# A change to a kernel

A Trainium2 kernel in Tile. Each change is traced through the code before it is run; then its result is given, and at the end why.

## The inputs

From the reference program:

~~~python
D_MODEL = 1024
BATCH = 1
SEQ = 2048
DEPTH = 1
DEC_BATCH = 8
DEC_SEQ = 16
PAST_LEN = 1024
CHUNK = 64
MIX_WIDTH = D_MODEL
RET_WIDTH = MIX_WIDTH // 2
RET_HEADS = 4
RET_HEAD_DIM = RET_WIDTH // RET_HEADS
SSM_WIDTH = MIX_WIDTH - RET_WIDTH
SSM_GROUP = 16
SSM_GROUPS = SSM_WIDTH // SSM_GROUP
SSM_STATE = 64
IN_WIDTH = 4 * RET_WIDTH + 2 * SSM_WIDTH
ROPE_BASE = 10000.0
EPS = 1e-6
DT_MIN = 1e-3
DT_MAX = 1e-1
LAMBDA_RE_MAX = -1e-4
kernel_name = "retnet_s5_parallel_heads_stream_step"
_first_inputs = setup_inputs
_narrow_inputs = setup_inputs
~~~

The reference program's inputs, by name, type and shape:

~~~text
x_prompt: float32 [1, 2048, 1024]
x_sample: float32 [8, 16, 1024]
state_ret: float32 [1, 8, 4, 128, 128]
state_ssm_re: float32 [1, 8, 32, 64]
state_ssm_im: float32 [1, 8, 32, 64]
norm_g: float32 [1, 1024]
w_in: float32 [1, 1024, 3072]
ret_norm_g: float32 [1, 4, 128]
ssm_lambda_re: float32 [1, 32, 64]
ssm_lambda_im: float32 [1, 32, 64]
ssm_log_step: float32 [1, 32]
ssm_b_re: float32 [1, 32, 64, 16]
ssm_b_im: float32 [1, 32, 64, 16]
ssm_c_re: float32 [1, 32, 16, 64]
ssm_c_im: float32 [1, 32, 16, 64]
ssm_d: float32 [1, 512]
w_glu: float32 [1, 512, 512]
b_glu: float32 [1, 512]
w_out: float32 [1, 1024, 1024]
final_norm_g: float32 [1024]
~~~

## The kernel

This version passes the check below. Parts that the changes do not touch are left out, as marked.

~~~python
import math
from contextlib import ExitStack
import numpy as np
import concourse.bass as bass
import concourse.tile as tile
from concourse import mybir
from concourse._compat import with_exitstack
F32 = mybir.dt.float32
F32R = mybir.dt.float32r
BF16 = mybir.dt.bfloat16
F16 = mybir.dt.float16
I32 = mybir.dt.int32
AF = mybir.ActivationFunctionType
OP = mybir.AluOpType
PSUM = bass.MemoryType.PSUM
DRAM = bass.MemoryType.DRAM
D = 1024
NK = 8
NH = 4
EPS = 1e-6
NCOL = 281
CW = 128 * 2 + 24 + NCOL + 16
HS = 1024.0
GAM = [1.0 - 2.0 ** (-5.0 - h) for h in range(NH)]
def host_constants():
# ... lines 26 to 33 left out
        sc = 128.0 ** -0.5
# ... lines 35 to 47 left out
    pos = np.concatenate([np.arange(2048), np.tile(1024 + np.arange(16), 8)]).astype(np.float32)
# ... lines 49 to 52 left out
def kernel_body(ctx: ExitStack, tc: tile.TileContext, eye, cst, rot, x_prompt, x_sample, state_ret,
# ... lines 54 to 59 left out
    V = nc.vector
    G = nc.gpsimd
    mm = nc.tensor.matmul
    tr = nc.tensor.transpose
    def dap(t, off, ap):
        return bass.AP(tensor=t.tensor, offset=t.offset + off, ap=ap)
    def pool(name, bufs=1, st=ctx, **kw):
        return st.enter_context(tc.tile_pool(name=name, bufs=bufs, **kw))
    def right(name, st):
        return pool(name, st=st, side="right", reuse_waits="tile")
    dr = pool("dr", space=DRAM)
    ps = pool("ps", space=PSUM)
    per = pool("per")
    ctx.enter_context(tc.manual_schedule())
    def pbank(tag, name):
        return ps.tile([128, 512], F32, tag=tag, name=name, bufs=2 if tag in ("pj", "aux") else 1)
    ud = dr.tile([512, 8, NCOL], F32, name="ud")
    gd = dr.tile([512, 8, NCOL], F32, name="gd")
    yd = dr.tile([512, 8, 280], F32, name="yd")
    od = dr.tile([17, 128, NH, 2, 128], F16, name="od")
    td = dr.tile([32, 128, 128], F32, name="td")
    wd = dr.tile([16, 128, 4, 128], F32, name="wd")
    C = per.tile([128, CW], F32, name="C")
    ident = per.tile([128, 128], F32, name="ident")
# ... lines 84 to 87 left out
    half_ = per.tile([128, 3], F32, name="half_")
# ... lines 89 to 94 left out
    gcol = per.tile([128, 20], F32, name="gcol")
    ones = per.tile([128, 128], F32, name="ones")
    V.memset(ones, 1.0)
    ngT, rgT, bgT = gcol[:, 0:8], gcol[:, 8:12], gcol[:, 12:16]
    ng2 = per.tile([128, 8], F32, name="ng2")
    ex = per.tile([128, 64], F32, name="ex")
    EX, egc, hwg = ex[:, 0:8].bitcast(I32), ex[:, 8:9].bitcast(I32), ex[:, 9:10].bitcast(I32)
    alc, alz, syc, tsc, icc = ex[:, 16:20], ex[:, 20:21], ex[:, 21:22], ex[:, 22:23], ex[:, 23:24]
    YS = per.tile([128, 16], F32, name="YS")
    def xrow(t):
        src = x_prompt if t < 16 else x_sample
        return dap(src, (t * 128 * D) if t < 16 else 0, [[D, 128], [1, D]])
    def orow(t):
        src = y_prompt if t < 16 else y_sample
        return dap(src, (t * 128 * D) if t < 16 else 0, [[D, 128], [1, D]])
    def rsqrt_col(out, ss, eb, tmp):
        G.tensor_tensor(tmp, ss, eb, OP.add)
        G.tensor_tensor(out, tmp, nhalf, OP.pow)
    class Hn:
        def __init__(self, t):
            self.t = t
        def load(self):
            self.x = R(self.t).rearrange("p k l n -> p (k l n)").bitcast(F32)
            dma(self.x, xrow(self.t))
        def stat(self):
            s = xp.tile([128, 4], F32, tag="xs", name="xs", bufs=3)
            self.s = s
            j = Sst.rearrange("p h a e -> p (h a e)").bitcast(BF16)
            act(j, self.x, AF.Square, scale=1.0 / (32.0 * HS), accum_out=s[:, 0:1])
            rsqrt_col(s[:, 2:3], s[:, 0:1], epsh, s[:, 1:2])
        def norm(self):
            V.tensor_scalar(self.x, self.x, self.s[:, 2:3], None, OP.mult)
        def half(self, q, bank="aux"):
            p = pbank(bank, "hnps")
            for j in range(4):
                k = 4 * q + j
                tr(p[:, j * 128:(j + 1) * 128], self.x[:, k * 128:(k + 1) * 128], ident)
            rt = R(self.t)
            hh = rt[:, 4 * q:4 * q + 4, 0, :]
            pv = p.rearrange("p (k n) -> p k n", k=4)
            act(hh, pv, AF.Copy)
            V.tensor_tensor(rt[:, 4 * q:4 * q + 4, 1, :], pv, hh, OP.subtract)
    wr = pool("wr", bufs=3)
    nraw = [0]
    def rawtile():
        nraw[0] += 1
        i = (nraw[0] - 1) % 8
        pl = wr if i < 3 else wr2
        return pl.tile([128, 512], F32, tag="raw", name="raw")
    class Ws:
        def __init__(self, src, dst, scale, group):
            self.src, self.dst, self.scale, self.group = src, dst, scale, group
        def load(self):
            self.raw = rawtile()
            o = self.raw
            if len(self.src.ap) == 3:
                o = o.rearrange("p (a b) -> p a b", b=128)
            dma(o, self.src)
        def split(self):
            d = self.t = self.dst()
            sc = self.group.gs[:, self.scale:self.scale + 1]
            act(d[:, 0, :], self.raw, AF.Copy, scale=sc)
            V.scalar_tensor_tensor(d[:, 1, :], self.raw, sc, d[:, 0, :], op0=OP.mult, op1=OP.subtract)
    def square(raw, a, vec):
        j = wr.tile([128, 512], BF16, tag="wv" if vec else "wj", name="wj", bufs=1)
        if vec:
            V.scalar_tensor_tensor(j, raw, 1.0, raw, op0=OP.mult, op1=OP.mult, accum_out=a)
        else:
            act(j, raw, AF.Square, accum_out=a)
    class Group:
        def __init__(self, srcs, h_=None, dst=None, norm=True):
            self.n, self.norm = len(srcs), norm
            self.ws = [Ws(src, dst(k) if dst else wtile, k if norm else 0, self) for k, src in enumerate(srcs)]
            self.h = h_
            self.gs = None
        def square(self, k, vec=False):
            if self.gs is None:
                self.c = per.tile([128, 32], F32, tag="gc", name="gc", bufs=2)
                self.gs, self.ss = self.c[:, 0:8], self.c[:, 8:16]
            square(self.ws[k].raw, self.ss[:, k:k + 1], vec)
        def pre(self):
            if self.norm:
                V.tensor_tensor(self.ss, self.ss, ng2, OP.mult)
        def mat(self, bank="sc"):
            self.p = pbank(bank, "nps")
            mm(self.p[:, 0:self.n], ones, self.ss[:, 0:self.n], start=True, stop=True)
        def fin(self):
            c = self.c
# ... lines 183 to 199 left out
            self.vs = per.tile([128, 4], F32, tag="hv", name="hv", bufs=2)
# ... lines 201 to 203 left out
        def scale(self, bank="sc"):
            self.pre()
            self.mat(bank)
            self.fin()
    def pump(gen, n=1):
        for _ in range(n):
            if next(gen, None) is None:
                return
# ... lines 212 to 216 left out
    EB = pt_.tile([128, 16, 2, 32], F32, name="EB")
    EA = pt_.tile([128, 16, 2, 9], F32, name="EA")
    h0 = pt_.tile([128, 2, 128], F32, name="h0")
    R8 = pt_.tile([128, 16], F32, name="R8")
    finp = pt_.tile([128, 2, 16], F32, name="finp")
    fins = pt_.tile([128, 2, 8, 16], F32, name="fins")
    R1a = right("hna", ctx).tile([128, 9, NK, 2, 128], F16, name="R1a")
    ring = pool("ring", bufs=16, side="right")
    rots = right("rots", ctx).tile([128, 17, 128], F32, name="rots")
    tp = right("tp", ctx)
    wr2 = pool("wr2", bufs=5, side="right")
    R1b = right("hnb", stR).tile([128, 8, NK, 2, 128], F16, name="R1b")
    def R(t):
        return R1a[:, t] if t < 9 else R1b[:, t - 9]
    stP = ctx.enter_context(ExitStack())
    zf = pool("setup", st=stP).tile([128, 8112], F32, name="zf")
    class Carve:
        def __init__(self):
            self.off, self.named = 0, {}
        def __call__(self, name, shape, bufs=1, share=None):
# ... lines 237 to 256 left out
    wtile = lambda: ring.tile([128, 2, 512], F16, tag="w", name="w")
    chunks = [((0, 1), 0), ((2, 3), 33), ((4, 5), 65), ((6, 7, 8), 97), ((9, 10, 11, 12), 145), ((13, 14, 15, 16), 209)]
    hns = {t: Hn(t) for t in range(17)}
    def ug_group(gate):
        return Group([dap(w_in, k * 128 * 3072 + (2560 if gate else 2048), [[3072, 128], [1, 512]]) for k in range(NK)])
    def head_group(h_):
        return Group([dap(w_in, k * 128 * 3072 + h_ * 128, [[3072, 128], [512, 4], [1, 128]]) for k in range(NK)], h_)
    gu = ug_group(False)
    wu = gu.ws
    smalls = sa("smalls", [32, 4, 128], share="wt")
    Sst = tp.tile([128, 2, 2, 128], F32, name="Sst", bufs=1)
# ... lines 268 to 283 left out
    def warm_up(n, w):
        for _ in range(n):
            mm(pw[:, 0:128], w, w, start=True, stop=True)
    warm_up(13, warm)
    def idle(n):
        for _ in range(n):
            yield 1
# ... lines 291 to 308 left out
    def s5_setup():
# ... lines 310 to 315 left out
        Z = sa("Z", [128, 12, 16])
        nz = [0]
        def z():
            nz[0] += 1
            return Z[:, nz[0] - 1, :]
# ... lines 321 to 337 left out
        WS = sa("WS", [128, 6, 192], share="ws")
        def exp_(out, x, n):
            M = 12582912.0 + 127.0
# ... lines 341 to 353 left out
        def powers(T, k):
            n = 1
            while n < k:
                e = min(2 * n, k)
                V.tensor_scalar(T[:, n:e, :], T[:, 0:e - n, :], 2.0 ** n, None, OP.mult)
                n = e
        dt = z()
        TH = sa("TH", [128, 12, 16])
        MG = sa("MG", [128, 4, 16])
# ... lines 363 to 370 left out
        CS = sa("CS", [128, 2, 12, 16])
# ... lines 372 to 415 left out
            def s(i):
                v = w[:, i, :n]
                if len(shape) == 3:
                    v = v.rearrange("p (a b) -> p a b", a=shape[1])
                return v
# ... lines 421 to 428 left out
        PW = sa("PW", [128, 2, 9, 16])
# ... lines 430 to 463 left out
        for b4 in range(8):
# ... lines 465 to 489 left out
            V.tensor_tensor(wt[:, 0], wt[:, 0], tw[:, 0, :, 0:8], OP.subtract)
            V.tensor_tensor(wt[:, 1], wt[:, 1], tw[:, 1, :, 0:8], OP.add)
            yield 1
            for r in range(2):
                for e in range(2):
                    dma(dap(wd, g0 * 65536 + r * 64 * 512 + (2 + e) * 128, [[512, 64], [65536, 2], [1, 128]]),
                        ct[e * 64:(e + 1) * 64, r, :, 1:9, :].rearrange("p q t c -> p q (t c)"))
            yield from idle(4)
            kp = pbank("aux", "kps")
            for q in range(2):
                g = g0 + q
                for r in range(2):
                    mm(kp[32 * q:32 * q + 32, 0:128], Bd[:, r, g, :], ct[:, r, q, 0:8, :].rearrange("p t c -> p (t c)"),
                       start=r == 0, stop=r == 1)
            ka = sa("ka", [64, 240], 2, share="ws")
            if b4 < 2:
                G.memset(ka[:, 0:112], 0.0)
            act(ka[:, 112:240], kp[:64, 0:128], AF.Copy)
            V.scalar_tensor_tensor(ka[:, 112:128], diag16, DT[:, b4:b4 + 1], ka[:, 112:128], op0=OP.mult, op1=OP.add)
            yield 1
            src = ka[:, 112:240]
            dma(dap(td, 32 * g0 * 128, [[128, 64], [65536, 8], [1, 128]]),
                bass.AP(tensor=src.tensor, offset=src.offset, ap=[src.ap[0], [-16, 8], [1, 128]]))
            for q in range(2):
                g = g0 + q
                pw_ = pbank("aux", "wps")
                for r in range(2):
                    tr(pw_[:, r * 128:(r + 1) * 128], wt[:, r, q].rearrange("p s c -> p (s c)"), ident)
                wst = sa("wst", [128, 2, 2, 64], 2)
                act(wst.rearrange("p e r n -> p r e n"), pw_[:, 0:256].rearrange("p (r e n) -> p r e n", r=2, e=2), AF.Copy)
                dma(dap(wd, g * 65536, [[512, 128], [1, 256]]), wst.rearrange("p e r n -> p (e r n)"))
                yield 1
        for E, nmax, i0 in ((EB, 32, 3), (EA, 8, 8)):
            V.memset(E[:, :, 0, 0:1], 1.0)
            V.memset(E[:, :, 1, 0:1], 0.0)
            n, i = 1, i0
            while n <= nmax:
                if n < E.shape[3]:
                    for r in range(2):
                        V.tensor_copy(E[:, :, r, n], CS[:, r, i, :])
                if 1 < n < nmax:
                    sh = [128, 16, n - 1]
                    ub = [CS[:, r, i, :, None].to_broadcast(sh) for r in range(2)]
                    yield from cmul(E[:, :, 0, n + 1:2 * n], E[:, :, 1, n + 1:2 * n], E[:, :, 0, 1:n], E[:, :, 1, 1:n], ub[0], ub[1], sh)
                yield 1
                n, i = 2 * n, i + 1
    s5_loads()
    dma(C, cst)
    setup = s5_setup()
    p = pbank("st", "smps")
    tr(p[:, 0:8], smalls[0:8, 0, :], ident[:8, :8])
    hns[0].stat()
    gu.square(0)
    hns[0].norm()
    gu.square(2, True)
    gu.square(1)
    V.tensor_copy(ngT, p[:, 0:8])
    V.tensor_tensor(ng2, ngT, ngT, OP.mult)
    hns[0].half(0, "aux")
    gu.square(3, True)
    hns[0].half(1, "tr")
    warm_up(20, ones)
    hns[1].stat()
    gu.square(4)
    gu.square(5, True)
    hns[1].norm()
    gu.square(6)
    gu.square(7, True)
    gu.scale()
    hns[1].half(0, "aux")
    wu[0].split()
    hns[1].half(1, "tr")
    wu[1].split()
    def rest_smalls():
        p = pbank("st", "smps")
        tr(p[:, 0:4], smalls[0:4, 1, :], ident[:4, :4])
        tr(p[:, 4:8], smalls[0:4, 2, :], ident[:4, :4])
        tr(p[:64, 8:16], smalls[0:8, 3, 0:64], ident[:8, :8])
        V.tensor_copy(rgT, p[:, 0:4])
        V.tensor_scalar(bgT, p[:, 4:8], 0.5, None, OP.mult)
        V.tensor_copy(DT, p[:64, 8:16])
    DT = sa("DT", [64, 8])
    pend_store = []
    def flush_store(keep=0):
        while len(pend_store) > keep:
            pend_store.pop(0)()
    xh = [None]
    def ubuf(ci, cb, gate):
        if gate or ci % 2:
            return ubp.tile([128, 576], F32, tag="ub", name="ub", bufs=4)
        if cb % 2 == 0:
            xh[0] = xp.tile([128, D], F32, tag="x", name="xu", bufs=2)
        return xh[0][:, 512 * (cb % 2):512 * (cb % 2) + 512]
    def evac(ci, cb, grp, gate, pj):
        ts, i0 = chunks[ci]
        nt = len(ts)
        npr, o = nt * 16, 0
        W = nt * 16 + (1 if i0 == 0 else 0)
        if 16 in ts:
            npr, W = 48, 72
        elif i0 == 0:
            o = 1
        ub = ubuf(ci, cb, gate)[:, 0:W * 8].rearrange("p (s j) -> p s j", s=8)
        dst = gd if gate else ud
        if gate:
            ev = lambda o_, i_: act(o_, i_, AF.Silu, scale=grp.inv)
        elif cb % 2:
            ev = lambda o_, i_: act(o_, i_, AF.Copy, scale=grp.inv)
        else:
            ev = lambda o_, i_: V.tensor_scalar(o_, i_, grp.inv, None, OP.mult)
        if i0 == 0:
            V.memset(ub[:, :, 0:1], 0.0)
        if 16 in ts:
            V.memset(ub[:, :, 48:72].rearrange("p s (b h) -> p s b h", h=3)[:, :, :, 0:1], 0.0)
        ev(ub[:, :, o:o + npr].rearrange("p s j -> p j s"), pj[:, :npr * 8].rearrange("p (j s) -> p j s", s=8))
        if 16 in ts:
            for hf in range(2):
                ev(ub[:, :, 49 + hf:49 + hf + 22:3].rearrange("p s b -> p b s"),
                   pj[:, 384:512].rearrange("p (b h s) -> p b h s", h=2, s=8)[:, :, hf, :])
        pend_store.append(lambda: dma(dap(dst, cb * 128 * 8 * NCOL + i0, [[8 * NCOL, 128], [NCOL, 8], [1, W]]), ub))
    def ug_mm(o, w, k, cb, t0, nt):
        rr, q = (R1a, t0) if t0 < 9 else (R1b, t0 - 9)
        hh = rr[:, q:q + nt, k, 0, :]
        hl = rr[:, q:q + nt, k, 1, :]
        c = slice(cb * 128, (cb + 1) * 128)
        ov = o[:, :nt * 128].rearrange("p (t n) -> p t n", t=nt)
        mm(ov, w[:, 0, c], hh, start=k == 0, stop=False)
        mm(ov, w[:, 0, c], hl, start=False, stop=False)
        mm(ov, w[:, 1, c], hh, start=False, stop=k == NK - 1)
    class Step:
        def __init__(self, h_, t, grp):
            self.h, self.t, self.grp, self.ws = h_, t, grp, grp.ws
        def proj(self, k):
            if k == 0:
                self.pj = pbank("pj", "pj")
            rt = R(self.t)
            hh, hl = rt[:, k, 0, :], rt[:, k, 1, :]
            w = self.ws[k].t
            mm(self.pj, hh, w[:, 0, :], start=k == 0, stop=False)
            mm(self.pj, hh, w[:, 1, :], start=False, stop=False)
            mm(self.pj, hl, w[:, 0, :], start=False, stop=k == NK - 1)
        def r0(self):
            h_, t = self.h, self.t
            pj = self.pj
            ct = rots[:, t, 0:64]
            st_ = rots[:, t, 64:128]
            inv, vs = self.grp.inv, self.grp.vs
            A = tp.tile([128, 2, 2, 64], F32, tag="A", name="A", bufs=1)
            Pm = tp.tile([128, 2, 2, 64], F32, tag="Pm", name="Pm", bufs=1)
            for o, c in ((Pm, st_), (A, ct)):
                V.scalar_tensor_tensor(o.rearrange("p q a d -> p (q a) d"), pj[:, 0:256].rearrange("p (q d) -> p q d", q=4),
                                       inv, c[:, None, :].to_broadcast([128, 4, 64]), op0=OP.mult, op1=OP.mult)
            self.rot = tp.tile([128, 2, 2, 64], F32, name="rot", bufs=3)
            for a in range(2):
                G.tensor_tensor(self.rot[:, :, a, :], A[:, :, a, :], Pm[:, :, 1 - a, :], OP.add if a else OP.subtract)
            self.vt = tp.tile([128, 128], F32, name="vt", bufs=2)
            i = 0 if t < 16 else 1
            act(self.vt, pj[:, 256:384], AF.Copy, scale=vs[:, i:i + 1])
            if t == 16:
                self.v2 = tp.tile([128, 2, 128], F32, name="v2", bufs=1)
                act(self.v2[:, 0, :], pj[:, 256:384], AF.Copy, scale=vs[:, 2:3])
                act(self.v2[:, 1, :], pj[:, 256:384], AF.Copy, scale=vs[:, 3:4])
            self.gg = tp.tile([128, 128], F32, name="gg", bufs=3)
            act(self.gg, pj[:, 384:512], AF.Silu, scale=inv)
        def r1(self):
            p = pbank("tr", "qkps")
            for q in range(2):
                tr(p[:, q * 128:(q + 1) * 128], self.rot[:, q].rearrange("p a d -> p (a d)"), ident)
            self.qkT = tp.tile([128, 2, 128], F32, name="qkT", bufs=2)
            act(self.qkT, p[:, 0:256].rearrange("p (q n) -> p q n", q=2), AF.Copy)
        def r1s(self):
            self.qm = tp.tile([128, 2, 128], F32, tag="Pm", name="qm", bufs=1)
            G.memset(self.qm, 0.0)
            for a in range(2):
                o, i = (z.rearrange("p (g b j) -> p g b j", g=4, b=2)[:, :, a, :] for z in (self.qm[:, a, :], self.qkT[:, 0, :]))
                act(o, i, AF.Copy)
        def r2(self):
            p = pbank("sc", "scps")
            mm(p[:, 0:128], self.qkT[:, 1, :], self.qkT[:, 0, :], start=True, stop=True)
            self.sm = tp.tile([128, 128], F32, tag="sm", name="sm", bufs=1)
            L = 128 if self.t < 16 else 16
            V.scalar_tensor_tensor(self.sm, p[:, 0:128], float(GAM[self.h] ** -L), cmask if self.t < 16 else smask,
                                   op0=OP.mult, op1=OP.mult)
        def stats(self, o):
            h_ = self.h
            s = tp.tile([128, 4], F32, name="ss", bufs=2)
            j = tp.tile([128, 128], BF16, name="sj", bufs=1)
            act(j, o, AF.Square, scale=128.0 ** -0.5, accum_out=s[:, 0:1])
            rsqrt_col(s[:, 2:3], s[:, 0:1], (ebp if self.t < 16 else ebs)[:, h_:h_ + 1], s[:, 1:2])
            self.on = tp.tile([128, 128], F32, name="on", bufs=1)
            V.scalar_tensor_tensor(self.on, o, s[:, 2:3], self.gg, op0=OP.mult, op1=OP.mult)
        def r3(self):
            h_, t = self.h, self.t
            po = pbank("o", "ops")[:, 0:128]
            pst = pbank("st", "stps")[:, 0:128]
            S0, S1 = Sst[:, h_ % 2, t % 2, :], Sst[:, h_ % 2, (t + 1) % 2, :]
            kr = self.rot[:, 1].rearrange("p a d -> p (a d)")
            if t > 0:
                mm(po, self.qkT[:, 0, :], S0, start=True, stop=False)
            mm(pst, kr, self.vt, start=True, stop=True)
            mm(po, self.sm, self.vt, start=t == 0, stop=True)
            if t > 0:
                V.scalar_tensor_tensor(S1, S0, float(GAM[h_] ** 128), pst, op0=OP.mult, op1=OP.add)
            else:
                V.tensor_copy(S1, pst)
            if t == 15:
                dma(dap(rs_prompt, h_ * 16384, [[128, 128], [1, 128]]), S1)
            self.stats(po)
        def r3s_load(self):
            self.Sb = tp.tile([128, 8, 128], F32, tag="Sb", name="Sb", bufs=1)
            dma(self.Sb, dap(state_ret, self.h * 16384, [[128, 128], [65536, 8], [1, 128]]))
        def r3s(self):
            h_ = self.h
            Sb = self.Sb
            po = pbank("o", "ops")
            mm(po[:, 0:128], self.sm, self.vt, start=True, stop=False)
            for b in range(2):
                for g in range(4):
                    r = slice(32 * g, 32 * g + 32)
                    mm(po[r, 0:128], self.qm[:, b, r], Sb[:, 2 * g + b, :], start=False, stop=b == 1)
            self.stats(po[:, 0:128])
        def states(self):
            Sb = self.Sb
            kr = self.rot[:, 1].rearrange("p a d -> p (a d)")
            pq = [pbank(b, "sst")[:, 0:256] for b in ("o", "st", "sc", "tr")]
            for q in range(4):
                r = slice(32 * q, 32 * q + 32)
                mm(pq[q], kr[r, :], self.v2[r].rearrange("p a e -> p (a e)"), start=True, stop=True)
            for q in range(4):
                sv = Sb[:, 2 * q:2 * q + 2, :]
                V.scalar_tensor_tensor(sv, sv, float(GAM[self.h] ** 16), pq[q].rearrange("p (b e) -> p b e", b=2),
                                       op0=OP.mult, op1=OP.add)
            dma(dap(rs_sample, self.h * 16384, [[128, 128], [65536, 8], [1, 128]]), Sb)
        def r4(self):
            a = alc[:, self.h:self.h + 1]
            oh = self.oh = tp.tile([128, 2, 128], F16, name="oh", bufs=2)
            act(oh[:, 0, :], self.on, AF.Copy, scale=a)
            V.scalar_tensor_tensor(oh[:, 1, :], self.on, a, oh[:, 0, :], op0=OP.mult, op1=OP.subtract)
        def st(self):
            dma(dap(od, self.t * 131072 + self.h * 256, [[1024, 128], [1, 256]]), self.oh.rearrange("p l n -> p (l n)"))
    stream, hooks = [], {}
    def hook(i, f):
        hooks.setdefault(max(int(i), 0), []).append(f)
    groups = []
    def add_group(grp, first, last):
        groups.append((grp, first, last))
    def add_ug(gate, grp):
        ws = grp.ws
        first = len(stream)
        for ci, (ts, _) in enumerate(chunks):
            t0, nt = ts[0], len(ts)
            if ci == 0 and not gate:
                banks = {}
                def slot(k, t0=t0, nt=nt, banks=banks):
                    if k == 0:
                        for cb, q in enumerate(("pj", "pj", "sc", "o")):
                            banks[cb] = pbank(q, "ups")
                    for cb in range(4):
                        ug_mm(banks[cb], ws[k].t, k, cb, t0, nt)
                for k in range(NK):
                    stream.append(lambda k=k, slot=slot: slot(k))
                for cb in range(4):
                    hook(len(stream) - 1, lambda cb=cb, ci=ci, banks=banks: evac(ci, cb, grp, gate, banks[cb]))
                hook(len(stream) + 3, flush_store)
                continue
            for cb in range(4):
                cur = {}
                def slot(k, cb=cb, t0=t0, nt=nt, cur=cur):
                    if k == 0:
                        cur[0] = pbank("pj", "ups")
                    ug_mm(cur[0], ws[k].t, k, cb, t0, nt)
                for k in range(NK):
                    stream.append(lambda k=k, slot=slot: slot(k))
                hook(len(stream) - 1, lambda cb=cb, ci=ci, cur=cur: evac(ci, cb, grp, gate, cur[0]))
                hook(len(stream) + 4, flush_store)
        add_group(grp, first, len(stream) - NK)
    seq = []
    def add_head(h_, tiles):
        grp = head_group(h_)
        first = len(stream)
        for t in tiles:
            st_ = Step(h_, t, grp)
            st_.at = len(stream)
            seq.append(st_)
            for k in range(NK):
                stream.append(lambda k=k, st_=st_: st_.proj(k))
        add_group(grp, first, len(stream) - NK)
    add_ug(False, gu)
    order = list(range(9)) + [16] + list(range(9, 16))
    add_head(0, order)
    add_ug(True, ug_group(True))
    for h_ in range(1, NH):
        add_head(h_, order)
    G0 = len(stream)
    SP0 = 290
    C1 = SP0 + 14
    PER = 34
    for s in seq:
        n = s.at
        hook(n + 7, s.r0)
        hook(n + 15, s.r1)
        hook(n + 18, s.r2)
        if s.t < 16:
            hook(n + 23, s.r3)
            hook(n + 28, s.r4)
            hook(n + 32, s.st)
        else:
            hook(n, s.r3s_load)
            hook(n + 16, s.r1s)
            hook(n + 22, s.r3s)
            hook(n + 28, s.states)
            hook(n + 30, s.r4)
            hook(n + 33, s.st)
    def prep(t, i, lat, gap=2):
        hn = hns[t]
        hook(i, hn.stat)
        hook(i + 4, hn.norm)
        hook(i + lat, lambda: hn.half(0))
        hook(i + lat + gap, lambda: hn.half(1))
    for k in range(2, NK):
        hook((0, 0, 1, 2, 3, 4)[k - 2], wu[k].split)
    for t, i, j in ((2, 0, 4), (3, 2, 6)):
        hook(i, hns[t].stat)
        hook(i + 1, hns[t].norm)
        hook(j, lambda t=t: hns[t].half(0))
        hook(j, lambda t=t: hns[t].half(1))
    hook(9, rest_smalls)
    for t, i, lat in ((4, 7, 10), (5, 12, 14), (6, 24, 22), (7, 32, 20), (8, 40, 20),
                      (9, 50, 18), (10, 58, 18), (11, 66, 18), (12, 76, 16), (13, 86, 20), (14, 96, 18), (15, 104, 18), (16, 112, 16)):
        prep(t, i, lat)
    for t, i in zip(range(9, 17), (12, 18, 25, 32, 42, 52, 62, 70)):
        hook(i, hns[t].load)
    for i in range(5):
        t, n = 4 * i, 1 if i == 4 else 4
        hook(64 + 14 * i, lambda t=t, n=n: dma(rots[:, t:t + n, :], dap(rot, t * 16384, [[128, 128], [16384, n], [1, 128]])))
    sp = [None]
    def s5(name, shape, dt=F32, bufs=1):
        return sp[0].tile(shape, dt, tag=name, name=name, bufs=bufs)
    class S5:
        def __init__(self, g):
            self.g = g
        def load_v(self):
            g = self.g
            x = xp.tile([128, D], F32, tag="x", name="uraw", bufs=2)
            self.ur = x[:, 0:2 * NCOL].rearrange("p (e n) -> p e n", e=2)
            self.vr = x[:, 2 * NCOL:2 * NCOL + 256].rearrange("p (e n) -> p e n", e=2)
            dma(self.vr, dap(wd, g * 65536, [[512, 128], [128, 2], [1, 128]]))
            for e in range(2):
                dma(self.ur[:, e, :], dap(ud, (2 * g + e) * 16 * 8 * NCOL, [[NCOL, 8], [8 * NCOL, 16], [1, NCOL]]))
        def load_y(self):
            g = self.g
            x = xp.tile([128, D], F32, tag="x", name="craw", bufs=2)
            self.cr = x[:, 0:512].rearrange("p (k n) -> p k n", k=4)
            dma(self.cr[:, 2:4, :], dap(wd, g * 65536 + 256, [[512, 128], [128, 2], [1, 128]]))
            for e in range(2):
                dma(self.cr[:, e, :], dap(td, (2 * g + e) * 2048, [[65536, 8], [128, 16], [1, 128]]))
        def split_u(self, l):
            if l == 0:
                self.U = s5("U5", [128, 2, 2, NCOL], F32R, 2)
                act(self.U[:, 0], self.ur, AF.Copy)
            else:
                V.tensor_tensor(self.U[:, 1], self.ur, self.U[:, 0].bitcast(F32), OP.subtract)
        def split_v(self, l):
            if l == 0:
                self.wv = s5("wv", [128, 2, 2, 128], F32R)
                act(self.wv[:, 0], self.vr, AF.Copy)
            else:
                V.tensor_tensor(self.wv[:, 1], self.vr, self.wv[:, 0].bitcast(F32), OP.subtract)
        def split_c(self, l):
            if l == 0:
                self.wc = s5("wc", [128, 2, 4, 128], F32R)
                act(self.wc[:, 0], self.cr, AF.Copy)
            else:
                V.tensor_tensor(self.wc[:, 1], self.cr, self.wc[:, 0].bitcast(F32), OP.subtract)
        def split_h(self, l):
            H, g = self.H, self.g
            if l == 0:
                self.hl = s5("hl", [128, 2, 2, NCOL], F32R)
                act(self.hl[:, 0], H, AF.Copy)
                G.tensor_copy(finp[:, :, g:g + 1], H[:, :, 256:257])
                for e in range(2):
                    G.tensor_copy(fins[:, e, :, g:g + 1], H[:, e, 259:281:3, None])
            else:
                V.tensor_tensor(self.hl[:, 1], H, self.hl[:, 0].bitcast(F32), OP.subtract)
        def tables(self, i):
            g = self.g
            if i == 0:
                self.E = s5("E5", [128, 2, NCOL])
                self.te = s5("gw", [128, 2, 280])
            E = self.E
            sh = [128, 8, 32]
            a = [EA[:, g, r, 0:8, None].to_broadcast(sh) for r in range(2)]
            b = [EB[:, g, r, None, :].to_broadcast(sh) for r in range(2)]
            tv = [self.te[:, r, 0:256].rearrange("p (a b) -> p a b", a=8) for r in range(2)]
            ev = [E[:, r, 0:256].rearrange("p (a b) -> p a b", a=8) for r in range(2)]
            if i == 0:
                V.tensor_tensor(ev[0], a[0], b[0], OP.mult)
                G.tensor_tensor(tv[0], a[1], b[1], OP.mult)
            elif i == 1:
                V.tensor_tensor(ev[1], a[0], b[1], OP.mult)
                G.tensor_tensor(tv[1], a[1], b[0], OP.mult)
            elif i == 2:
                V.tensor_tensor(ev[0], ev[0], tv[0], OP.subtract)
            elif i == 3:
                V.tensor_tensor(ev[1], ev[1], tv[1], OP.add)
                self.Rm = s5("Rm", [128, NCOL])
                V.tensor_scalar(self.Rm, scanm, R8[:, g:g + 1], None, OP.mult)
            else:
                G.tensor_copy(E[:, :, 256:257], EA[:, g, :, 8:9])
                for r in range(2):
                    V.tensor_copy(E[:, r, 257:281].rearrange("p (b k) -> p b k", k=3),
                                  EB[:, g, r, None, 0:3].to_broadcast([128, 8, 3]))
        def v(self):
            self.pv = [pbank("aux", "vps") for e in range(2)]
            for e in range(2):
                for i, (a, b) in enumerate(((0, 0), (0, 1), (1, 0))):
                    mm(self.pv[e][:, 0:280], self.wv[:, a, e, :], self.U[:, b, e, 1:NCOL], start=i == 0, stop=i == 2)
            self.Vs = s5("Vs", [128, 2, NCOL])[:, :, 0:280]
            for e in range(2):
                for r in range(2):
                    act(self.Vs[e * 64:(e + 1) * 64, r, :], self.pv[e][r * 64:(r + 1) * 64, 0:280], AF.Copy)
        def rot1(self, i):
            E = self.E
            if i == 0:
                self.t4 = [s5(f"q{j}", [128, NCOL]) for j in range(4)]
            v, e = ((0, 0), (1, 1), (1, 0), (0, 1))[i]
            V.tensor_tensor(self.t4[i][:, 1:], self.Vs[:, v, :], E[:, e, 1:], OP.mult)
        def rot2(self, i):
            t4 = self.t4
            if i == 0:
                self.Dv = s5("dh", [128, 2, NCOL])
                V.memset(self.Dv[:, :, 0:1], 0.0)
            Dv = self.Dv
            G.tensor_tensor(Dv[:, i, 1:], t4[2 * i][:, 1:], t4[2 * i + 1][:, 1:], OP.subtract if i else OP.add)
            G.tensor_copy(Dv[:, i, 257:280:3], h0[:, i, self.g::16])
        def scan(self, i):
            if i == 0:
                self.Gs = s5("Vs", [128, 2, NCOL])
            V.tensor_tensor_scan(self.Gs[:, i, :], self.Rm, self.Dv[:, i, :], 0.0, OP.mult, OP.add)
        def unrot(self, i):
            E, Gs = self.E, self.Gs
            if i == 0:
                self.t4 = [s5(f"q{j}", [128, NCOL]) for j in range(4)]
            t4 = self.t4
            V.tensor_tensor(t4[2 * i], Gs[:, 0, :], E[:, i, :], OP.mult)
            G.tensor_tensor(t4[2 * i + 1], Gs[:, 1, :], E[:, 1 - i, :], OP.mult)
        def states(self, i):
            t4 = self.t4
            if i == 0:
                self.H = s5("dh", [128, 2, NCOL])
            e, r = i // 2, i % 2
            q = slice(e * 64, (e + 1) * 64)
            V.tensor_tensor(self.H[r * 64:r * 64 + 64, e, :], t4[2 * r][q], t4[2 * r + 1][q], OP.add if r else OP.subtract)
        def y(self):
            self.py = [pbank("aux", "yps") for e in range(2)]
            for e in range(2):
                o = self.py[e][:, 0:280]
                for i, (a, b) in enumerate(((0, 0), (0, 1), (1, 0))):
                    mm(o, self.wc[:, a, e, :], self.U[:, b, e, 1:NCOL], start=i == 0, stop=False)
                for i, (a, b) in enumerate(((0, 0), (0, 1), (1, 0))):
                    mm(o, self.wc[:, a, 2 + e, :], self.hl[:, b, e, 0:280], start=False, stop=i == 2)
        def out(self):
            self.ys = ubp.tile([128, 576], F32, tag="ub", name="ysb", bufs=4)[:, 0:560].rearrange("p (e n) -> p e n", e=2)
            for e in range(2):
                act(self.ys[:, e, :], self.py[e][:, 0:280], AF.Copy)
        def gelu1(self):
            self.gw = s5("gw", [128, 2, 280])
            act(self.gw, self.ys, AF.Square, scale=0.044715 ** 0.5, accum_out=YS[:, self.g:self.g + 1])
        def gelu2(self):
            V.scalar_tensor_tensor(self.gw, self.gw, 1.0, self.ys, op0=OP.add, op1=OP.mult)
        def gelu3(self):
            act(self.gw, self.gw, AF.Tanh, scale=0.7978845608028654)
        def gelu4(self):
            V.scalar_tensor_tensor(self.ys, self.gw, 1.0, self.ys, op0=OP.add, op1=OP.mult)
        def store(self):
            for e in range(2):
                dma(dap(yd, (2 * self.g + e) * 16 * 8 * 280, [[280, 8], [8 * 280, 16], [1, 280]]), self.ys[:, e, :])
    gps = [S5(g) for g in range(16)]
    for g, q in enumerate(gps):
        n = C1 + PER * g
        hook(n - 18, q.load_v)
        hook(n + 3, q.load_y)
        for f, at in ((q.split_v, (-7, -5)), (q.split_u, (-6, -4)), (q.tables, (-2, 0, 2, 4, 6)), (q.rot1, (7, 8, 10, 12)),
                      (q.rot2, (14, 17)), (q.scan, (18, 20)), (q.unrot, (21, 23)), (q.states, (26, 27, 29, 31)),
                      (q.split_c, (28, 32)), (q.split_h, (33, 36))):
            for i, j in enumerate(at):
                hook(n + j, lambda f=f, i=i: f(i))
        hook(n + 5, q.v)
        hook(n + 45, q.y)
        hook(n + 45, q.out)
        hook(n + 47, q.gelu1)
        hook(n + 49, q.gelu2)
        hook(n + 52, q.gelu3)
        hook(n + 55, q.gelu4)
        hook(n + 58, q.store)
    S5END = C1 + PER * 15 + 60
    def ssm_states():
        pt = pbank("aux", "fps")
        for r in range(2):
            tr(pt[:16, r * 128:(r + 1) * 128], finp[:, r, :], ident)
        for r in range(2):
            tr(pt[:, 256 + r * 128:384 + r * 128], fins[:, r].rearrange("p b g -> p (b g)"), ident)
        so = s5("E5", [128, 2, NCOL]).rearrange("p r n -> p (r n)")[:, 0:512].rearrange("p (a b) -> p a b", a=4)
        act(so[:16, 0:2, :], pt[:16, 0:256].rearrange("p (r n) -> p r n", r=2), AF.Copy)
        act(so[:, 2:4, :], pt[:, 256:512].rearrange("p (r n) -> p r n", r=2), AF.Copy)
        for r, (dp, ds) in enumerate(((hre_prompt, hre_sample), (him_prompt, him_sample))):
            for e in range(2):
                dma(dap(dp, e * 64, [[128, 16], [1, 64]]), so[:16, e, r * 64:(r + 1) * 64])
                dma(dap(ds, e * 64, [[128, 128], [1, 64]]), so[:, 2 + e, r * 64:(r + 1) * 64])
    hook(S5END - 12, ssm_states)
    wgh = {}
    def wgdst(k):
        def f():
            tg = ("wc", "hl")[k // 2]
            if k % 2 == 0:
                wgh[tg] = s5(tg, [128, 2, 2, 512], F16)
            return wgh[tg][:, k % 2]
        return f
    gg_ = Group([dap(w_glu, k * 128 * 512, [[512, 128], [1, 512]]) for k in range(4)], dst=wgdst, norm=False)
    wgl = gg_.ws
    class Wo:
        def __init__(self):
            srcs = [[dap(w_out, k * 128 * D + hf * 512, [[D, 128], [1, 512]]) for k in range(NK)] for hf in range(2)]
            self.sq = [[Ws(srcs[hf][k], None, k, self) for k in range(NK)] for hf in range(2)]
            self.ws = [[Ws(srcs[hf][k], wtile, k, self) for k in range(NK)] for hf in range(2)]
            self.c = None
        def square(self, hf, k):
            if self.c is None:
                self.c = per.tile([128, 64], F32, name="woc")
                self.gs = self.c[:, 0:8]
            square(self.sq[hf][k].raw, self.c[:, 16 + 8 * hf + k:17 + 8 * hf + k], hf)
        def pre(self):
            c = self.c
            V.tensor_tensor(c[:, 16:24], c[:, 16:24], c[:, 24:32], OP.add)
            for _ in range(2):
                V.tensor_tensor(c[:, 16:20], c[:, 16:20], rgT, OP.mult)
        def mat(self):
            self.p = pbank("sc", "nps")
            mm(self.p[:, 0:8], ones, self.c[:, 16:24], start=True, stop=True)
        def norms(self):
            self.hk = self.c[:, 8:16].bitcast(I32)
            V.tensor_scalar(self.hk, self.p[:, 0:8].bitcast(I32), 24, None, OP.logical_shift_right)
# ... lines 1032 to 1046 left out
    def ymax1():
        p = pbank("sc", "nps")
        tr(p[:16, 0:128], YS, ident)
        V.tensor_reduce(yc[:16, 0:1], p[:16, 0:128], mybir.AxisListType.X, OP.max)
        V.tensor_scalar(yc[:16, 4:20], ident[:16, :16], yc[:16, 0:1], None, OP.mult)
    def ymax2():
        p = pbank("sc", "nps")
        mm(p[:, 0:16], ones[:16, :], yc[:16, 4:20], start=True, stop=True)
        V.tensor_reduce(yc[:, 0:1], p[:, 0:16], mybir.AxisListType.X, OP.max)
        hy, e = yc[:, 1:2].bitcast(I32), yc[:, 2:4].bitcast(I32)
# ... lines 1057 to 1096 left out
    YM = C1 + PER * 15 + 51
# ... lines 1098 to 1107 left out
    class Glu:
        def __init__(self, t):
            self.t, self.th = t, {}
        def loadg(self):
            t = self.t
            if t < 2:
                self.g = [s5(tg, [128, 2, 280]) for tg in (("E5", "gw"), ("Vs", "dh"))[t]]
            else:
                g = zp.tile([128, 1120], F32, tag="i1", name="gt", bufs=2).rearrange("p (c n) -> p c n", c=4)
                self.g = [g[:, 0:2, :], g[:, 2:4, :]]
            for h, g in enumerate(self.g):
                dma(g, dap(gd, t * NCOL + 1 + h * 256 * 8 * NCOL, [[8 * NCOL, 128], [128 * 8 * NCOL, 2], [1, 280]]))
        def zg(self, h):
            g = self.g[h]
            G.tensor_tensor(g, g, zb[:, 2 * h:2 * h + 2, self.t, :], OP.mult)
        def split(self):
            z = zb[:, :, self.t, :]
            self.hl = s5("U5", [128, 4, 2, 280], F16, 2)
            act(self.hl[:, :, 0, :], z, AF.Copy, scale=syc)
            for c in (slice(0, 2), slice(2, 4)):
                V.scalar_tensor_tensor(self.hl[:, c, 1, :], z[:, c], syc, self.hl[:, c, 0, :], op0=OP.mult, op1=OP.subtract)
        def mmul(self, k2):
            cb, k0 = k2 // 2, 2 * (k2 % 2)
            if k0 == 0:
                self.p = pbank("aux" if cb % 2 else "pj", "glps")[:, 0:280]
            p = self.p
            c = slice(cb * 128, (cb + 1) * 128)
            for k in (k0, k0 + 1):
                wt, hl = wgl[k].t, self.hl[:, k]
                mm(p, wt[:, 0, c], hl[:, 0, :], start=k == 0, stop=False)
                mm(p, wt[:, 0, c], hl[:, 1, :], start=False, stop=False)
                mm(p, wt[:, 1, c], hl[:, 0, :], start=False, stop=k == 3)
        def tanh(self, cb):
            pl, tg, bufs = ([(sp[0], q, 1) for q in ("q0", "q1", "q2", "q3", "Rm", "wv")] + [(ubp, "ub", 4)] * 2)[(4 * self.t + cb) % 8]
            th = self.th[cb] = pl.tile([128, 280], F32, tag=tg, name="th", bufs=bufs)
            act(th, self.p, AF.Tanh, scale=tsc, bias=bgT[:, cb:cb + 1])
        def gate(self, cb):
            th = self.th[cb]
            V.scalar_tensor_tensor(zb[:, cb, self.t, :], th, 1.0, self.g[cb // 2][:, cb % 2, :], op0=OP.add, op1=OP.mult)
    zb = R1a.rearrange("p t k l n -> p (t k l n)").bitcast(F32)[:, 0:8960].rearrange("p (c t n) -> p c t n", c=4, t=8)
    def loadz(cb):
        dma(zb[:, cb].rearrange("p t n -> p (t n)"), dap(yd, cb * 128 * 2240, [[2240, 128], [1, 2240]]))
    for cb, n in enumerate((H3 + 30, H3 + 46, H3 + 62, S5END + 2)):
        hook(n, lambda cb=cb: loadz(cb))
# ... lines 1152 to 1166 left out
    class Out:
        def __init__(self, t):
            self.t, self.p = t, {}
        def load(self):
            m = self.m = zp.tile([128, 8, 2, 128], F16, tag="mh", name="mh", bufs=3)
            nc.sync.dma_start_transpose(m[:, 0:4].rearrange("p k l n -> p (k l) n"), dap(od, self.t * 131072, [[1024, 128], [1, 1024]]))
            self.x = xp.tile([128, D], F32, tag="x", name="xo", bufs=2)
            dma(self.x, xrow(self.t))
# ... lines 1175 to 1190 left out
        def part(self, i, lo, hi, ks):
            m = self.m
            hf = lo // 512
            cw = slice(lo - 512 * hf, hi - 512 * hf)
            if ks[0] == 0:
                self.p[i] = pbank("aux" if i % 2 else "pj", "outps")[:, 0:hi - lo]
            p = self.p[i]
            for k in ks:
                w = wog.ws[hf][k].t
                mm(p, m[:, k, 0, :], w[:, 0, cw], start=k == 0, stop=False)
                mm(p, m[:, k, 0, :], w[:, 1, cw], start=False, stop=False)
                mm(p, m[:, k, 1, :], w[:, 0, cw], start=False, stop=k == NK - 1)
        def mmul(self, i, lo, hi, first=0):
            self.part(i, lo, hi, range(first, NK))
            c, p = slice(lo, hi), self.p[i]
            if lo == 0:
                self.s = zp.tile([128, 8], F32, name="fs", bufs=2)
                self.r = zp.tile([128, D], F32, name="res", bufs=2)
            V.scalar_tensor_tensor(self.x[:, c], p, icc, self.x[:, c], op0=OP.mult, op1=OP.add)
            act(self.r[:, c], self.x[:, c], AF.Square, scale=1.0 / 32.0, accum_out=self.s[:, i:i + 1])
        def fin(self):
            s = self.s
            V.tensor_tensor(s[:, 3:4], s[:, 0:1], s[:, 1:2], OP.add)
            rsqrt_col(s[:, 5:6], s[:, 3:4], epsc, s[:, 4:5])
            for c in (slice(0, 512), slice(512, 1024)):
                V.scalar_tensor_tensor(self.r[:, c], self.x[:, c], s[:, 5:6], fg[:, c], op0=OP.mult, op1=OP.mult)
# ... lines 1217 to 1232 left out
        def store(self):
            dma(orow(self.t), self.r)
# ... lines 1235 to 1239 left out
            def slot(t=t, k=k):
                glus[t].mmul(k)
            stream.append(slot)
    zp = None
    def due(i):
        return 30 * max(min(i, 104) - 20, 0) // 84 + 150 * max(i - 104, 0) // (SP0 - 104)
    for i, slot in enumerate(stream):
# ... lines 1247 to 1254 left out
        if i == SP0:
            assert next(setup, None) is None
            stP.close()
            sp[0] = pool("s5", st=stP)
    assert not hooks, hooks
    fg = zp.tile([128, D], F32, tag="i1", name="fg", bufs=2)
# ... lines 1261 to 1280 left out
_CONST_NAMES = ['eye', 'cst', 'rot']
_INS = ['x_prompt', 'x_sample', 'state_ret', 'state_ssm_re', 'state_ssm_im', 'norm_g', 'w_in', 'ret_norm_g',
        'ssm_lambda_re', 'ssm_lambda_im', 'ssm_log_step', 'ssm_b_re', 'ssm_b_im', 'ssm_c_re', 'ssm_c_im',
        'ssm_d', 'w_glu', 'b_glu', 'w_out', 'final_norm_g']
_OUTS = [(1, 2048, 1024), (8, 16, 1024), (1, 1, 4, 128, 128), (1, 1, 32, 64), (1, 1, 32, 64),
         (1, 8, 4, 128, 128), (1, 8, 32, 64), (1, 8, 32, 64)]
def kernel(**inputs):
# ... lines 1288 to 1291 left out
    from concourse.bass_utils import run_bass_kernel_spmd as _run
    nc = _bacc.Bacc("TRN2", target_bir_lowering=False, num_devices=1)
    eye, cst, rot = host_constants()
    arrays, args = {}, []
    for name, a in [("eye", eye), ("cst", cst), ("rot", rot)] + [(n, inputs[n]) for n in _INS]:
        a = _np.ascontiguousarray(a)
        arrays[f"in_{name}_dram"] = a
        args.append(nc.dram_tensor(f"in_{name}_dram", a.shape, _mybir.dt.from_np(a.dtype), kind="ExternalInput").ap())
    for i, shape in enumerate(_OUTS):
        args.append(nc.dram_tensor(f"out_{i}_dram", shape, _mybir.dt.float32, kind="ExternalOutput").ap())
# ... lines 1302 to 1306 left out
~~~

## The check

Each version is built for the chip and then run in the instruction-level simulator with its race detector on. The run must end, and the outputs must be finite and agree with the reference within bounds. A version can fail by a data race, a semaphore race, a deadlock, NaN or inf, wrong values, a read of memory that it has not written, or a refusal by the build. The simulator fills memory that was never written with NaN and refuses most reads of bytes that still belong to an earlier tile. Tile gives a tile its slot at its first write; tiles of one tag take their slots in the order in which the code first writes them, while other ready work may be reordered; a deadlock over slots is found when the kernel is built.

## Change 1, to the kernel above

~~~diff
--- before.py
+++ after.py
@@ -687,14 +687,16 @@
             if t > 0:
                 mm(po, self.qkT[:, 0, :], S0, start=True, stop=False)
             mm(pst, kr, self.vt, start=True, stop=True)
-            mm(po, self.sm, self.vt, start=t == 0, stop=True)
             if t > 0:
                 V.scalar_tensor_tensor(S1, S0, float(GAM[h_] ** 128), pst, op0=OP.mult, op1=OP.add)
             else:
                 V.tensor_copy(S1, pst)
             if t == 15:
                 dma(dap(rs_prompt, h_ * 16384, [[128, 128], [1, 128]]), S1)
-            self.stats(po)
+            self.po = po
+        def r3b(self):
+            mm(self.po, self.sm, self.vt, start=self.t == 0, stop=True)
+            self.stats(self.po)
         def r3s_load(self):
             self.Sb = tp.tile([128, 8, 128], F32, tag="Sb", name="Sb", bufs=1)
             dma(self.Sb, dap(state_ret, self.h * 16384, [[128, 128], [65536, 8], [1, 128]]))
@@ -702,12 +704,11 @@
             h_ = self.h
             Sb = self.Sb
             po = pbank("o", "ops")
-            mm(po[:, 0:128], self.sm, self.vt, start=True, stop=False)
             for b in range(2):
                 for g in range(4):
                     r = slice(32 * g, 32 * g + 32)
-                    mm(po[r, 0:128], self.qm[:, b, r], Sb[:, 2 * g + b, :], start=False, stop=b == 1)
-            self.stats(po[:, 0:128])
+                    mm(po[r, 0:128], self.qm[:, b, r], Sb[:, 2 * g + b, :], start=b == 0, stop=False)
+            self.po = po[:, 0:128]
         def states(self):
             Sb = self.Sb
             kr = self.rot[:, 1].rearrange("p a d -> p (a d)")
@@ -786,17 +787,19 @@
     PER = 34
     for s in seq:
         n = s.at
-        hook(n + 7, s.r0)
+        hook(n + 8, s.r0)
         hook(n + 15, s.r1)
         hook(n + 18, s.r2)
         if s.t < 16:
             hook(n + 23, s.r3)
-            hook(n + 28, s.r4)
-            hook(n + 32, s.st)
+            hook(n + 24, s.r3b)
+            hook(n + 29, s.r4)
+            hook(n + 34, s.st)
         else:
             hook(n, s.r3s_load)
-            hook(n + 16, s.r1s)
+            hook(n + 17, s.r1s)
             hook(n + 22, s.r3s)
+            hook(n + 24, s.r3b)
             hook(n + 28, s.states)
             hook(n + 30, s.r4)
             hook(n + 33, s.st)
~~~

### Trace

1. The diff, hunk by hunk.
 - Hunk 1: `r3` loses the `sm` matmul and `stats`, and keeps `self.po = po`. A new `r3b` issues the `sm` matmul into that PSUM tile (tag `o`, one buffer) and then calls `stats`.
 - Hunk 2: `r3s` loses its opening `sm` matmul. The eight `qm` matmuls change to `start=b == 0, stop=False`, and `self.po` is kept.
 - Hunk 3: `r0` moves from +7 to +8. For t<16, `r3b` is added at +24, `r4` moves 28→29 and `st` 32→34. For t=16, `r1s` moves 16→17 and `r3b` is added at +24. Tags touched through timing include `pj`, `A`, `Pm`, `rot`, `vt`, `gg`, `sm`, `on`, `ss`, `oh`, `o`, `gc`, `hv`.

2. Accumulation for prompt tiles.
 - At t=0, `r3` issues no matmul on `po`. `r3b` runs `mm(self.po, self.sm, self.vt, start=self.t == 0, stop=True)` with start True, so the tile is first written there.
 - At t=1, 8 and 15, `r3` writes `qkT·S0` with start=True and `r3b` adds with start=False.
 - Between the two, `pst` goes to tag `st`, and slot n+24 projects into `pj`. No other `start` falls in bank `o`. The sum has the same two terms as before.

3. Accumulation for t=16. Does the start on quadrant 3 wipe quadrant 0 before b=1?
 - The order is b=0 with g=0..3 (all start), then b=1 with g=0..3 (no start), then `r3b` over all 128 partitions with start False, because t is 16.
 - Each output is `po[r, 0:128]` with r = 32g..32g+31, exactly one quadrant. The Trainium skill's PSUM page says a first matmul clears bits over the bank times only the quadrants it writes, and that groups in different quadrants of one bank are independent.
 - After b=0, columns 0:128 have their bits set in all four quadrants. b=1 adds, and `sm·vt` adds. The old sum had the same three terms in another order. No unwritten row is read, since the four quadrants cover 128 rows.
 - These matmuls all have K=128, so they differ by column tile and not by row tile; the warning about different row tiles in one bank does not apply.

4. Order of slot and hooks. The old `r0` at n+7 needs `proj(7)`, which is stream slot n+7, so the slot is issued before its hooks. `hook` appends to a list, and steps register in `seq` order; the loop that runs the lists is partly left out (lines 1247 to 1254). Consecutive steps are 8 slots apart, or further across the gate group.

5. `pj` (2 buffers) with the later `r0`.
 - Step n takes its bank at slot n, the next at n+8, and the one after at n+16. `r0` of step n now reads at n+8, after the next step's `proj(0)`, which uses the other bank.
 - The bank taken at n+8 was last used by the step at n−8, whose `r0` ran at n. The reader is issued first.
 - At the end of head 0, gate chunk 0 takes a bank at n+8 and its next block at n+16: the same spacing. At G0, even if `mmul(0)` takes a bank at once, cb=2 comes four slots later, after the hook at G0. This closes.

6. `vt` (2 buffers). It is written at n+8 and n+16, and the first slot is retaken at n+24 by the `r0` of step s+2. `r3b` of s reads `vt` at n+24 too.
 - Is the read issued before the retake? Step s registers its hooks two loop trips earlier, so its `r3b` stands ahead of that `r0` in the list. The old code had the same tie at n+23, between `r3` and `r0`.
 - Had the new tile's first write come first, the in-order engines could have locked. With appended order it does not. The same holds for t=16: `r3b` of 16 at n+24 precedes `r0` of tile 10.

7. `Pm` with one buffer, shared by `qm`.
 - For t=16 at n: its own `r0` is at n+8, tile 9's `r0` writes `Pm` at n+16 and consumes it through the `G.tensor_tensor` calls there, `r1s` writes `qm` at n+17, `r3s` reads it at n+22, and tile 10's `r0` takes `Pm` at n+24.
 - Left at n+16, `r1s` would have come ahead of tile 9's `r0`, which would then need the slot before `r3s` had read `qm`. The diff moves `r1s` to 17, which restores the order. `qkT` from n+15 is still live, as its slot is retaken at n+31.

8. Remaining rotations.
 - `rot` (3): n+8, retaken n+32; last read at n+23, or n+28 by `states`. Safe.
 - `gg` (3): n+8, retaken n+32; read at n+24 in `stats`. Safe.
 - `sm` (1): n+18, retaken n+26; read at n+24. Safe.
 - `on` (1): n+24, retaken n+32; read by `r4` at n+29, or n+30 for t=16. Safe. `ss` is used inside `stats` only.
 - `oh` (2): n+29, retaken n+45; stored at n+34. Safe.
 - `v2`: written at t=16 only, read at n+28.

9. Bank `o` with one buffer. For prompt steps it is held from n+23 to n+24; the next `r3` is at n+31. For t=16 it is held from n+22 to n+24, `states` takes `o` at n+28, and tile 9's `r3` at n+31. The tile before, t=8, finishes at n+16. Holders do not overlap, and `r3b` uses the object kept in `self.po`, so the name resolves. Engine operands are unchanged in kind: PE writes PSUM, ACT and V read it, and GpSimd still sees SBUF only.

10. State chain. `S1` is still written in `r3` at n+23, and the next `r3` at n+31 reads it. Tile 16 does not touch `Sst`. Order 8, 16, 9 keeps t%2 consistent: tile 8 writes index 1 and tile 9 reads index 1.

11. `gc` and `hv` (2 buffers). `grp.inv` and `grp.vs` of a head are now last read one slot into the following group. The group after that takes the same `gc` slot when it squares. Its hooks are in omitted lines, so the exact slot cannot be shown. The printed ring of 16 weight tiles covers two groups, and a head lasts 17·8 = 136 slots. The printed lines give no conflict.

12. Tail. Head 3's tile 15 has n = G0−8, so `st` lands at G0+26 instead of G0+24. Several Glu tiles of eight `mmul` slots follow G0, so no hook is left over for `assert not hooks`. `Out.load` reads `od`, and its hook positions are left out. Tile 15 would have to be loaded within the first 26 slots after G0 for the two extra slots to matter, and no printed line says so.

13. Weighing. No fault was found. The riskiest new accesses are the `vt` read in `r3b` at n+24, closed by the append in `hook`, and the per-quadrant starts in `r3s`, closed by the quadrant-wise zero region. The residual doubt is the unseen group and `Out` hooks. The forecast is a pass.

Verdict before the run: it passes the check (chance of passing: 83 in 100).

### Result

The version passed the check. It also gave the right result on a Trainium2 chip.

## Why change 1 passed

A near version deadlocked:

~~~text
DeadlockException: Deadlock detected!
Tile Pm_8445 (needed by I-8446, InstTensorScalarPtr from kernel.py::640) is waiting for a slot of tag 'Pm' (without tag= or offset=, a tile's tag is its name) of pool 'tp' (bufs=1); all of that tag's slots are held by qm_8440.
Tile nps_8491 (needed by I-8492, InstMatmult from kernel.py::180) is waiting for a slot of tag 'sc' of pool 'ps' (bufs=1); all of that tag's slots are held by scps_8462.
If the tiles on a line above must be live at the same time, raise bufs= for their tag or give some of them another tag.
  line 1305, in kernel: with _tile.TileContext(nc) as tc:
~~~

From that version to this one:

~~~diff
--- before.py
+++ after.py
@@ -798,5 +798,5 @@
         else:
             hook(n, s.r3s_load)
-            hook(n + 16, s.r1s)
+            hook(n + 17, s.r1s)
             hook(n + 22, s.r3s)
             hook(n + 24, s.r3b)
~~~

The riskiest place is tag `Pm`, with `bufs=1`, which the rotation product and `qm` share. For tile 16 at slot n, tile 9 follows at n+8, so moving `hook(n + 8, s.r0)` puts tile 9's `r0` at n+16. `hook(n + 17, s.r1s)` keeps `qm` behind it: tile 9's `Pm` is written and read at n+16, `qm` takes the slot at n+17, `r3s` reads it at n+22, and tile 10's `r0` retakes it at n+24.

The near version differs only in `hook(n + 16, s.r1s)`. `hook` appends, and tile 16 registers before tile 9, so `qm_8440` takes the slot first. The message shows `Pm_8445` waiting on it. The likely rest of the cycle: that write blocks VectorE. `r2`'s VectorE read of `scps_8462` waits behind it, so `nps_8491` cannot get `sc`. That matmul holds up TensorE ahead of `r3s`, which alone would free `qm`.

Before the change, `r0` at +7 put tile 9's at n+15, ahead of `r1s` at n+16. The deciding rule comes from the code and the message: with one slot, a later first write waits for every reader of the earlier tile. The near version gave no program for a chip; this version was also right on one.

The trace in hindsight. The forecast was right. Step 7 decided it: it placed tile 9's `r0` at n+16 and `qm` at n+17, and said that at n+16 `r1s` "would have come ahead of tile 9's `r0`", which is the near version's deadlock. It left out how VectorE and the `sc` bank close the cycle. Step 6's tie at n+24 recounts correctly: `r3b` is appended before the `r0` two steps on. Steps 4, 11 and 12 lean on left-out lines: the loop that runs the hooks, the squaring hooks and the `Out.load` hooks. The pass settles the doubts of 11 and 12 for this version.

To carry over. When a hook that first writes a one-slot tag is moved, list every other tile of that tag by slot and, at equal slots, by append order. Each tile's last reader must come before the next tile's first write where, as in the near version, that reader waits behind work that the blocked write holds up.
